# A change to a kernel

A Trainium2 kernel in Tile. Each change is traced through the code before it is run; then its result is given, and at the end why.

## The inputs

From the reference program:

~~~python
D_MODEL = 1024
BATCH = 1
SEQ = 1024
DEPTH = 1
GRID_W = 64
HEAD_DIM = 64
D_MIX = D_MODEL
A_HEADS = 8
A_KV_HEADS = 2
B_HEADS = 8
A_WIDTH = A_HEADS * HEAD_DIM
A_KV_WIDTH = A_KV_HEADS * HEAD_DIM
B_WIDTH = B_HEADS * HEAD_DIM
SPLITS = (A_WIDTH, A_KV_WIDTH, A_KV_WIDTH, A_WIDTH, B_WIDTH, B_WIDTH, B_WIDTH, B_WIDTH)
D_IN = sum(SPLITS)
Q_BLOCK = 128
AXIS_DIM = HEAD_DIM // 2
ROPE_PAIRS = AXIS_DIM // 2
ROPE_THETA = 10000.0
NA_KH = 8
NA_KW = 16
NA_COL_BLOCK = 16
NA_BAND = NA_COL_BLOCK + NA_KW
EPS = 1e-6
kernel_name = "hymba_gqa_axialrope_natten_encoder"
_drawn_inputs = setup_inputs
def setup_inputs(seed: int = 0) -> dict:
    key = jax.random.key(seed)
    ks = jax.random.split(key, 9)
    x = jax.random.normal(ks[0], (BATCH, SEQ, D_MODEL), jnp.float32)
    norm_gain = 1.0 + 0.02 * jax.random.normal(ks[1], (DEPTH, D_MODEL), jnp.float32)
    w_in = jax.random.normal(ks[2], (DEPTH, D_MODEL, D_IN), jnp.float32) * D_MODEL ** -0.5
    q_norm_a = 1.0 + 0.02 * jax.random.normal(ks[3], (DEPTH, HEAD_DIM), jnp.float32)
    k_norm_a = 1.0 + 0.02 * jax.random.normal(ks[4], (DEPTH, HEAD_DIM), jnp.float32)
    na_rpb = 0.02 * jax.random.normal(ks[5], (DEPTH, B_HEADS, 2 * NA_KH - 1, 2 * NA_KW - 1), jnp.float32)
    w_out = jax.random.normal(ks[6], (DEPTH, D_MIX, D_MODEL), jnp.float32) * D_MIX ** -0.5
    final_norm_gain = 1.0 + 0.02 * jax.random.normal(ks[7], (D_MODEL,), jnp.float32)
    return {"x": x, "norm_gain": norm_gain, "w_in": w_in, "q_norm_a": q_norm_a,
            "k_norm_a": k_norm_a, "na_rpb": na_rpb, "w_out": w_out,
            "final_norm_gain": final_norm_gain}
def setup_inputs(seed=0):
    import zlib
    import numpy as np
    out = dict(_drawn_inputs(seed))
    spreads = {}
    factors = {'norm_gain': 8.0,
     'q_norm_a': 8.0,
     'k_norm_a': 8.0,
     'na_rpb': 34.614,
     'final_norm_gain': 8.194}
    for name, (base, spread) in spreads.items():
        noise = np.random.default_rng([zlib.crc32(name.encode()), seed]).standard_normal(out[name].shape)
        drawn = base * np.exp(spread * noise) if base else spread * noise
        out[name] = __import__('jax').numpy.asarray(drawn.astype(out[name].dtype))
    for name, factor in factors.items():
        out[name] = (out[name] * factor).astype(out[name].dtype)
    return out
~~~

## The kernel

This version passes the check below.

~~~python
from contextlib import ExitStack
import numpy as np
import concourse.bass as bass
import concourse.tile as tile
from concourse import mybir
from concourse.bass_isa import ReduceOp
from concourse._compat import with_exitstack
F32 = mybir.dt.float32
F16 = mybir.dt.float16
BF16 = mybir.dt.bfloat16
AF = mybir.ActivationFunctionType
OP = mybir.AluOpType
AX = mybir.AxisListType
PSUM = bass.MemoryType.PSUM
DRAM = bass.MemoryType.DRAM
P = 128
KC = 8
NU = 8
GC = 256
NH = 8
D = 64
NX = 4
ALO = 960
SKEW_A, SKEW_B = 4, 6
FILL_A = [(4, 4.2), (7, 3.4)]
FILL_A_END = 3
FILL_B = [(12, 3.3), (24, 3), (2, 2.5)]
FILL_B_END = 3
LOAD_V_AT = (2, 3, 4, 14, 30, 31, 38, 46)
SPLIT_AT = (39, 55, 56)
SPLIT_DELAY = (1, 2, 1, 3)
NEG = -1.0e38
EPS = 1e-6
LN_P = 14.0 * float(np.log(2.0))
SLOTS = {"both": (16384, 2048, 4), "qc": (24576, 2048, 2), "stg1": (28672, 2048, 3), "stg": (16384, 2048, 8)}
def _place():
    off = 0
    for kind, n, size in (("t", 5, 1536), ("p32", 3, 1536), ("ptb", 6, 1536), ("th", 2, 2048), ("ob", 2, 2048), ("y", 1, 2048)):
        SLOTS[kind] = (off, size, n)
        off += n * size
    assert off <= AREA
AREA = 34816
_place()
KVA, QA, QB, KB, VB, GA, GB = 0, 1, 3, 5, 7, 11, 9
ROW0 = [min(max(r - 4, 0), 8) for r in range(16)]
class Flow:
    POS = ("pre", "mid", "post")
    def __init__(self):
        self.slot = 0
        self.due = {}
        self.queue = []
        self.credit = 0.0
    def at(self, delay, pos, fn, *a):
        self.due.setdefault((self.slot + delay, pos), []).append((fn, a))
    def run(self, pos):
        for fn, a in self.due.pop((self.slot, pos), []):
            fn(*a)
    def add(self, *gens):
        self.queue += gens
    def fill(self, n):
        self.credit += n
        while self.credit >= 1.0 and self.queue:
            try:
                next(self.queue[0])
                self.credit -= 1.0
            except StopIteration:
                self.queue.pop(0)
        if not self.queue:
            self.credit = 0.0
    def step(self, n, first=None, second=None, last=None):
        self.run("pre")
        if first:
            first()
        self.run("mid")
        if second:
            second()
        self.run("post")
        self.fill(n)
        if last:
            last()
        self.slot += 1
@with_exitstack
def kernel_body(ctx: ExitStack, tc: tile.TileContext, x: bass.AP, w: bass.AP, wo: bass.AP,
                              gain_in: bass.AP, gain_out: bass.AP, qk_gain: bass.AP, rpb: bass.AP,
                              rope: bass.AP, colmask: bass.AP, headmask: bass.AP, out: bass.AP):
    nc = tc.nc
    act, dve, pool, pe, sp = nc.scalar, nc.vector, nc.gpsimd, nc.tensor, nc.sync
    one = ctx.enter_context(tc.tile_pool(name="one", bufs=1))
    wraw = ctx.enter_context(tc.tile_pool(name="wraw", bufs=2))
    whl = ctx.enter_context(tc.tile_pool(name="whl", bufs=2))
    tiny = ctx.enter_context(tc.tile_pool(name="tiny", bufs=8))
    ps_s = ctx.enter_context(tc.tile_pool(name="ps_s", bufs=2, space=PSUM))
    ps_v = ctx.enter_context(tc.tile_pool(name="ps_v", bufs=2, space=PSUM))
    ps_p = ctx.enter_context(tc.tile_pool(name="ps_p", bufs=2, space=PSUM))
    dram = ctx.enter_context(tc.tile_pool(name="dram", bufs=1, space=DRAM))
    ctx.enter_context(tc.manual_schedule(engines={pe.engine}))
    fl = Flow()
    at = fl.at
    def dap(t, off, ap):
        return bass.AP(tensor=t.tensor, offset=t.offset + off, ap=ap)
    def rows_of(t, u, width, off, n):
        R, j = divmod(u, 4)
        return dap(t, (R * 512 + j * 16) * width + off, [[64 * width, 8], [width, 16], [1, n]])
    ar = one.tile([P, 17, 512], F32, name="ar").rearrange("p a b -> p (a b)")
    rq = one.tile([P, 9, 512], F32, name="rq").rearrange("p a b -> p (a b)")
    def carve(store, off, shape, dt):
        n = 4 if dt == F32 else 2
        t = store[:, off // 4:off // 4 + int(np.prod(shape)) * n // 4]
        t = t if n == 4 else t.bitcast(dt)
        if len(shape) == 1:
            return t
        names = "abcdef"[:len(shape)]
        return t.rearrange(f"p ({' '.join(names)}) -> p {' '.join(names)}", **dict(zip(names, shape)))
    def area(off, shape, dt):
        return carve(ar, off, shape, dt)
    turn = {}
    def slot(kind, shape, dt):
        off, size, n = SLOTS[kind]
        k = turn[kind] = turn.get(kind, -1) + 1
        return area(off + k % n * size, shape[1:], dt)
    def w4(i, shape, dt, name):
        if i >= 4:
            return area((i - 4) * 4096, shape[1:], dt)
        return one.tile(shape, dt, tag=f"w{i}", name=name)
    def r6(i, shape, dt, name):
        if i >= 2:
            return carve(rq, (i - 2) * 6144, shape[1:], dt)
        return one.tile(shape, dt, tag=f"r{i}", name=name)
    def tn(name, n=1, tag="t"):
        return tiny.tile([P, n], F32, tag=tag, name=name)
    raw, wp, late, x2 = {}, {}, {}, {}
    def load_w(g):
        if g == 15:
            t = x2["a"] = wraw.tile([P, 2, 1024], F32, tag="raw", name="x2a")
            for u in range(2):
                x2[u] = t[:, u]
                load_x2(u)
            return
        raw[g] = wraw.tile([P, KC, GC], F32, tag="raw", name=f"raw{g}")
        if g in gate:
            pool.tensor_copy(raw[g][:, 0, :1], xr[gate[g]][:, 1:])
        pool.dma_start(raw[g], w[g] if g < 13 else wo[g - 13])
    xts, gate = [], {}
    g8 = one.tile([P, 8], F32, name="g8")
    ones = area(0, [P], F32)[:1]
    grow = one.tile([P, 1024], F32, tag="gain", name="gain_i")[:1]
    gain = ps_s.tile([P, 1024], F32, tag="s", name="gain_p")
    dve.memset(ones, 1.0)
    mh = one.tile([P, NU], F32, name="mh")
    pool.memset(mh, -0.5)
    qkg = one.tile([P, 4, D], F32, name="qkg")
    hm = one.tile([P, 2], F32, name="hm")
    def load_x(u):
        xts.append(w4(u % NX, [P, 1024], F32, f"x{u}"))
        (act if u == 0 else sp).dma_start(xts[u], rows_of(x, u, 1024, 0, 1024))
    sp.dma_start(grow, dap(gain_in, 0, [[1024, 1], [1, 1024]]))
    load_x(0)
    sp.dma_start(g8, dap(gain_in, 0, [[8, P], [1, 8]]))
    for c in range(2):
        cs = slice(c * 512, (c + 1) * 512)
        pe.matmul(gain[:, cs], ones, grow[:, cs], start=True, stop=True)
    raw[0] = wraw.tile([P, KC, GC], F32, tag="raw", name="raw0")
    for i in range(2):
        sp.dma_start(raw[0][:, 4 * i:4 * i + 4], w[0, :, 4 * i:4 * i + 4])
    load_x(1)
    raw[1] = wraw.tile([P, KC, GC], F32, tag="raw", name="raw1")
    def load_w1(*cs):
        for i in cs:
            sp.dma_start(raw[1][:, 2 * i:2 * i + 2], w[1, :, 2 * i:2 * i + 2])
    load_w1(*range(2))
    sm = one.tile([P, 96], F32, name="sm")
    S_, RC, EC = 0, 17, 34
    GX, GXI, GQ, GK, SCA = 51, 52, 53, 54, 55
    SCB, NSB, FB, VF = 56, 58, 60, 62
    G2 = 70
    def col(i, n=1):
        return sm[:, i:i + n]
    def scale_gain():
        dve.tensor_reduce(out=col(GX), in_=g8, axis=AX.X, op=OP.max, apply_absolute_value=True)
        pool.partition_all_reduce(col(GXI), col(GX), P, ReduceOp.max)
        dve.tensor_scalar(col(GXI), col(GXI), 1e-30, 2.0 ** -10, op0=OP.max, op1=OP.mult)
        dve.reciprocal(col(GX), col(GXI))
    tabs = one.tile([P, 4, NU, D], F32, tag="klo", name="tabs")
    def tables_in():
        sp.dma_start(qkg, dap(qk_gain, 0, [[0, P], [D, 4], [1, D]]))
        sp.dma_start(hm, headmask)
        for k in range(2):
            sp.dma_start(tabs[:, k], rope[k])
    def tables():
        for k, dst in ((0, GQ), (2, GK)):
            dve.tensor_reduce(out=col(dst), in_=qkg[:, k, :], axis=AX.X, op=OP.max, apply_absolute_value=True)
            dve.tensor_scalar(col(dst), col(dst), 1e-30, 2.0 ** -12, op0=OP.max, op1=OP.mult)
        dve.tensor_tensor(col(SCA), col(GQ), col(GK), op=OP.mult)
        dve.tensor_scalar(col(SCA), col(SCA), 0.125, None, op0=OP.mult)
        for dst in (GQ, GK):
            dve.reciprocal(col(dst), col(dst))
        for k in range(4):
            dve.tensor_scalar(qkg[:, k, :], qkg[:, k, :], col(GQ if k < 2 else GK), None, op0=OP.mult)
    def scale_tab(k):
        pool.tensor_tensor(tabs[:, k], tabs[:, k % 2], qkg[:, k:k + 1, :].to_broadcast([P, NU, D]), op=OP.mult)
    hT = [one.tile([P, KC, 1024], F16, tag=f"hT{i}", name=f"hT{i}") for i in range(2)]
    xhl, xr = {}, {}
    def x_sq(u, e):
        xhl[u] = one.tile([P, 2, 1024], F16, tag=f"m{u % 4}", name=f"xhl{u}")
        xr[u] = tn(f"xs{u}", 2, "xs")
        junk = xhl[u][:, 0].bitcast(BF16)
        if e is act:
            act.activation(junk, xts[u], AF.Square, accum_out=xr[u][:, :1])
        else:
            dve.tensor_tensor_reduce(out=junk, in0=xts[u], in1=xts[u], scale=1.0, scalar=0.0, op0=OP.mult,
                                     op1=OP.add, accum_out=xr[u][:, :1])
    def x_rs(u):
        t = xr[u]
        dve.tensor_scalar(t[:, :1], t[:, :1], 1.0 / 1024, EPS, op0=OP.mult, op1=OP.add)
        pool.tensor_tensor(t[:, 1:], t[:, :1], mh[:, :1], op=OP.pow)
        pool.tensor_tensor(t[:, 1:], t[:, 1:], col(GX), op=OP.mult)
    def x_y(u):
        dve.scalar_tensor_tensor(xts[u], xts[u], xr[u][:, 1:], gain, op0=OP.mult, op1=OP.mult)
        act.activation(xhl[u][:, 0], xts[u], AF.Copy)
        x_t(u, 0)
    def x_lo(u, e):
        e.tensor_tensor(xhl[u][:, 1], xts[u], xhl[u][:, 0], op=OP.subtract)
        x_t(u, 1)
    def x_t(u, i):
        sp.dma_start_transpose(hT[i][:, :, u * P:(u + 1) * P], xhl[u][:, i])
    wss = {}
    def prep_a(g):
        if g < 15:
            t = whl.tile([P, 2, KC, GC], F16, tag="whl", name=f"whl{g}")
        else:
            if g == 15:
                late["w"] = one.tile([P, 2, 2, KC, GC], F16, tag="hT0", name="whl15")
            t = late["w"][:, g - 15]
        wp[g] = (t[:, 0], t[:, 1])
        wss[g] = tn(f"wss{g}", 1, "ws")
        if g:
            act.activation(wp[g][0].bitcast(BF16), raw[g], AF.Square, accum_out=wss[g])
            return
        late["half"] = tn("wssh", 1, "ws")
        act.activation(wp[g][0][:, :4].bitcast(BF16), raw[g][:, :4], AF.Square, accum_out=late["half"])
    def prep_a2(g):
        dve.tensor_tensor_reduce(out=wp[g][0][:, 4:].bitcast(BF16), in0=raw[g][:, 4:], in1=raw[g][:, 4:], scale=1.0,
                                 scalar=late["half"], op0=OP.mult, op1=OP.add, accum_out=wss[g])
    def prep_b(g):
        tot = tn(f"wst{g}", 1, "ws")
        pool.partition_all_reduce(tot, wss[g], P, ReduceOp.add)
        dve.tensor_scalar(wss[g], tot, 2.0 ** -28, 1e-30, op0=OP.mult, op1=OP.add)
        pool.tensor_tensor(col(S_ + g), wss[g], mh[:, :1], op=OP.pow)
    def prep_c(g):
        for i in range(0, KC, KC // 2):
            s = slice(i, i + KC // 2)
            act.activation(wp[g][0][:, s], raw[g][:, s], AF.Copy, scale=col(S_ + g))
    def prep_d(g):
        ready.add(g)
        n = KC if g == 0 else KC // 2
        for i in range(0, KC, n):
            s = slice(i, i + n)
            dve.scalar_tensor_tensor(wp[g][1][:, s], raw[g][:, s], col(S_ + g), wp[g][0][:, s], op0=OP.mult, op1=OP.subtract)
        if g > 1:
            prep_e(g)
        if g == 15:
            load_x2(4)
            load_x2(5)
    ready = set()
    def prep_e(g):
        dve.reciprocal(col(RC + g), col(S_ + g))
        if g < 13:
            dve.tensor_scalar(col(RC + g), col(RC + g), col(GXI), None, op0=OP.mult)
        if g in (KVA, QA, QA + 1):
            t = col(EC + g)
            dve.reciprocal(t, col(RC + g))
            dve.tensor_tensor(t, t, t, op=OP.mult)
            dve.tensor_scalar(t, t, EPS, None, op0=OP.mult)
        if g >= GB and g < 13:
            dve.tensor_scalar(col(G2 + g - GB), col(RC + g), 0.5, None, op0=OP.mult)
        if g == KB + 1:
            fin_scales()
        if g == GB + 1:
            vfac()
    def prep(g):
        d = 0 if g < 4 else 2 if g == 4 else 1 if g < 9 else 1
        at(d + 1, "pre", prep_a, g)
        at(d + 2, "pre", prep_b, g)
        at(d + 3, "pre", prep_c, g)
        at(d + 3, "post", prep_d, g)
        if g + 2 < 17:
            at(d + 4, "pre", load_w, g + 2)
    def fin_scales():
        for hh in range(2):
            t = col(SCB + hh)
            dve.tensor_tensor(t, col(RC + QB + hh), col(RC + KB + hh), op=OP.mult)
            dve.tensor_scalar(t, t, 2.0 ** 28 / 8, None, op0=OP.mult)
            dve.tensor_scalar(col(NSB + hh), t, -1.0, None, op0=OP.mult)
        dve.reciprocal(col(FB, 2), col(SCB, 2))
    def vfac():
        for hh in range(2):
            t = tn(f"vf{hh}", 1, "ws")
            dve.tensor_tensor(t, col(RC + VB + hh), col(G2 + hh), op=OP.mult)
            dve.tensor_scalar(col(VF + 4 * hh, 4), t.to_broadcast([P, 4]), 2.0 ** 14, None, op0=OP.mult)
    def chunks(ops, n):
        for i in range(0, len(ops), n):
            for o in ops[i:i + n]:
                pe.matmul(*o[0], **o[1])
            yield
    def proj_pair(g, up, lhs, evac):
        pt = ps_p.tile([P, 2, GC], F32, tag="pj", name=f"pj{g}_{up}")
        assert g in ready
        hi, lo = wp[g]
        trips = ((0, hi), (0, lo), (1, hi))
        if (g, up) in ((KVA, 0), (QA, 0)):
            seq = [(k, a, b) for a, b in ((0, hi), (1, hi), (0, lo)) for k in range(KC)]
        else:
            seq = [(k, a, b) for k in range(KC) for a, b in trips]
        for i in range(2):
            ops = [((pt[:, i], lhs(a, k, 2 * up + i), b[:, k]), dict(start=n == 0, stop=n == 23))
                   for n, (k, a, b) in enumerate(seq)]
            yield from chunks(ops, 6)
        evac(pt)
    def from_h(a, k, u):
        return hT[a][:, k, u * P:(u + 1) * P]
    kTa = r6(0, [P, NU, 3, P], F16, "kTa")
    va = r6(1, [P, NU, 2, 2, D], F16, "va")
    qTa = [carve(rq, 8192 * i, [NU, 4, P], F16) for i in range(2)]
    def norm_rope(g, up, src, nh, kq, done):
        n = 2 * nh
        s3 = src.rearrange("p a (h d) -> p a h d", d=D)
        if g == KVA:
            both = slot("both", [P, 2, 2, nh, D], F32)
        else:
            both = w4((0, 1, 8, 9)[up] if g == QA + 1 else 4 + up, [P, 2, 2, nh, D], F32, f"qn{g}_{up}")
        qn, t2 = both[:, 0], both[:, 1]
        sq = t2
        t = tiny.tile([P, 2, NU], F32, tag="t8", bufs=4, name=f"nt{g}_{up}")
        def a():
            act.activation(qn, s3, AF.Copy)
            act.activation(sq, s3, AF.Square)
        def b():
            dve.tensor_reduce(out=t[:, 0, :n], in_=sq.rearrange("p a h d -> p (a h) d"), axis=AX.X, op=OP.add)
            dve.tensor_scalar(t[:, 0, :n], t[:, 0, :n], 1.0 / D, col(EC + g), op0=OP.mult, op1=OP.add)
            pool.tensor_tensor(t[:, 1, :n], t[:, 0, :n], mh[:, :n], op=OP.pow)
        def c():
            rs = t[:, 1, :n].rearrange("p (a h) -> p a h", a=2)[:, :, :, None].to_broadcast([P, 2, nh, D])
            dve.tensor_tensor(qn, qn, rs, op=OP.mult)
            C = tabs[:, 2 * kq, 2 * up:2 * up + 2, None, :].to_broadcast([P, 2, nh, D])
            Sn = tabs[:, 2 * kq + 1, 2 * up:2 * up + 2, None, :].to_broadcast([P, 2, nh, D])
            for a0, b0 in ((0, 32), (32, 0)):
                pool.tensor_tensor(t2[:, :, :, a0:a0 + 32], qn[:, :, :, b0:b0 + 32], Sn[:, :, :, a0:a0 + 32],
                                   op=OP.mult)
            qc = slot("qc", [P, 2, nh, D], F32)
            dve.tensor_tensor(qc, qn, C, op=OP.mult)
            pool.tensor_tensor(qn, qc, t2, op=OP.add)
        at(1, "pre", a)
        at(1, "mid", b)
        at(1, "post", c)
        done(qn)
    def qa_gen(hh, up):
        def evac(pt):
            g = QA + hh
            stg = slot("stg1", [P, 2, 4, P], F16)
            a, b = (0, D) if hh == 0 else (D, 0)
            def fin(q):
                at(2, "pre", lambda: act.activation(stg[:, :, :, a:a + D], q, AF.Copy))
                at(2, "mid", lambda: dve.tensor_tensor(stg[:, :, :, b:b + D], q, stg[:, :, :, a:a + D], op=OP.subtract))
                def tr():
                    sp.dma_start_transpose(qTa[hh][:, 2 * up:2 * up + 2].rearrange("p i h t -> p (i h) t"),
                                           stg.rearrange("p i a b -> p (i a b)"))
                at(2, "post", tr)
            norm_rope(g, up, pt, 4, 0, fin)
        yield from proj_pair(QA + hh, up, from_h, evac)
    def kva_gen(up):
        def evac(pt):
            stg = slot("stg1", [P, 2, 3, P], F16)
            vs = pt[:, :, P:].rearrange("p a (h d) -> p a h d", d=D)
            at(1, "pre", lambda: act.activation(va[:, 2 * up:2 * up + 2, :, 0, :], vs, AF.Copy, scale=2.0 ** -14))
            def vlo():
                for i in range(2):
                    dve.scalar_tensor_tensor(va[:, 2 * up + i, :, 1, :], vs[:, i], 2.0 ** -14,
                                             va[:, 2 * up + i, :, 0, :], op0=OP.mult, op1=OP.subtract)
            at(1, "mid", vlo)
            def fin(k):
                def hi():
                    act.activation(stg[:, :, :2, :D], k, AF.Copy)
                    act.activation(stg[:, :, :2, D:], k, AF.Copy)
                at(2, "pre", hi)
                at(2, "mid", lambda: dve.tensor_tensor(stg[:, :, 2, :].rearrange("p a (h d) -> p a h d", d=D), k,
                                                       stg[:, :, :2, :D], op=OP.subtract))
                def tr():
                    sp.dma_start_transpose(kTa[:, 2 * up:2 * up + 2].rearrange("p i a t -> p (i a) t"),
                                           stg.rearrange("p i a b -> p (i a b)"))
                at(2, "post", tr)
            norm_rope(KVA, up, pt[:, :, :P], 2, 1, fin)
        yield from proj_pair(KVA, up, from_h, evac)
    qTb = [[one.tile([P, 4, 4, P], F16, tag=f"q{i}{R}", name=f"qTb{i}{R}") for R in range(2)] for i in range(2)]
    khh = one.tile([P, NH, 1024], F16, tag="khh", name="khh")
    def qb_gen(hh, up):
        def evac(pt):
            stg = slot("stg", [P, 2, 2, 2, 2, D], F16)
            p4 = pt.rearrange("p a (h e d) -> p a h e d", e=2, d=D)
            def hi():
                for e in range(2):
                    act.activation(stg[:, :, :, e, e, :], p4[:, :, :, e, :], AF.Copy, scale=2.0 ** -14)
            def lo():
                for e in range(2):
                    for i in range(2):
                        dve.scalar_tensor_tensor(stg[:, i, :, e, 1 - e, :], p4[:, i, :, e, :], 2.0 ** -14,
                                                 stg[:, i, :, e, e, :], op0=OP.mult, op1=OP.subtract)
                j = 2 * up % 4
                sp.dma_start_transpose(qTb[hh][up // 2][:, j:j + 2].rearrange("p j h t -> p (j h) t"),
                                       stg.rearrange("p i a b c d -> p (i a b c d)"))
            at(1, "pre", hi)
            at(1, "mid", lo)
        yield from proj_pair(QB + hh, up, from_h, evac)
    khs = {}
    def kb_gen(hh, pr, R):
        if "klo" not in late:
            late["klo"] = one.tile([P, 4, 1024], F16, tag="klo", name="klo")
        klo = late["klo"]
        hi, lo = wp[KB + hh]
        pt = ps_p.tile([P, 512], F32, tag="pj", name=f"kb{hh}_{pr}_{R}")
        ops = []
        for k in range(KC):
            for a, b in ((0, hi), (1, hi), (0, lo)):
                mv = hT[a][:, k, R * 512:(R + 1) * 512].rearrange("p (j r c) -> p r j c", j=4, r=8)
                ops.append(((pt, b[:, k, pr * P:(pr + 1) * P], mv),
                            dict(start=len(ops) == 0, stop=len(ops) == 23)))
        yield from chunks(ops, 3)
        if R == 0:
            khs[0] = slot("stg", [P, 1024], F16)
        kt = khs[0]
        cs = slice(R * 512, (R + 1) * 512)
        pp = 2 * hh + pr
        at(1, "pre", lambda: act.activation(kt[:, cs], pt, AF.Copy, scale=2.0 ** -14))
        at(1, "mid", lambda: dve.scalar_tensor_tensor(klo[:, pp, cs], pt, 2.0 ** -14, kt[:, cs],
                                                      op0=OP.mult, op1=OP.subtract))
        if R == 1:
            def cp():
                for e in range(2):
                    for half in range(2):
                        sp.dma_start(khh[half * D:(half + 1) * D, 2 * pp + e], kt[e * D:(e + 1) * D])
            at(1, "post", cp)
    vscr = dram.tile([1024, 2, 512], F16, name="vscr")
    def vb_gen(hh, up):
        def evac(pt):
            stg = slot("stg", [P, 2, 4, 2, D], F16)
            p4 = pt.rearrange("p a (h d) -> p a h d", d=D)
            at(1, "pre", lambda: act.activation(stg[:, :, :, 0, :], p4, AF.Copy, scale=2.0 ** -14))
            def lo():
                for i in range(2):
                    dve.scalar_tensor_tensor(stg[:, i, :, 1, :], p4[:, i], 2.0 ** -14, stg[:, i, :, 0, :],
                                             op0=OP.mult, op1=OP.subtract)
                    sp.dma_start(rows_of(vscr, 2 * up + i, 1024, hh * 512, 512),
                                   stg[:, i].rearrange("p a b c -> p (a b c)"))
            at(1, "mid", lo)
        yield from proj_pair(VB + hh, up, from_h, evac)
    mixA, mixB = {}, {}
    def g_gen(g, up, mix, cols, isb):
        def evac(pt):
            th = slot("th", [P, 2, GC], F32)
            at(1, "pre", lambda: act.activation(th, pt, AF.Tanh, scale=col(G2 + g - GB)))
            m = mix[up][:, :, cols]
            def mul():
                if isb:
                    dve.scalar_tensor_tensor(m, th, 1.0, pt, op0=OP.add, op1=OP.mult)
                    return
                dve.scalar_tensor_tensor(th, th, 1.0, pt, op0=OP.add, op1=OP.mult)
                dve.scalar_tensor_tensor(m, th, col(G2 + g - GB), m, op0=OP.mult, op1=OP.mult)
            at(1, "mid", mul)
            if g == GA + 1 and up < 2:
                for i in range(2):
                    at(SPLIT_DELAY[2 * up + i], "pre", os_a, 2 * up + i)
                    at(SPLIT_DELAY[2 * up + i] + 1, "pre", os_b, 2 * up + i)
                    at(SPLIT_DELAY[2 * up + i] + 1, "post", os_c, 2 * up + i)
            if g == GA + 1 and up == 3:
                at(1, "post", alloc_x2)
        yield from proj_pair(g, up, from_h, evac)
    def group(g, gens):
        def first(gen):
            prep(g + 1)
            yield from gen
        return [first(gens[0]) if g < 16 else gens[0], *gens[1:]]
    pv, sums, pts, hls = {}, {}, {}, {}
    def a_qk(i, hh, u, h):
        s = ps_s.tile([P, 1024], F32, tag="s", name=f"s{hh}_{u}_{h}")
        q = qTa[hh][:, u, h]
        for c in range(2):
            pe.matmul(s[:, c * 512:(c + 1) * 512], q, kTa[:, 4 * c:4 * c + 4, hh], start=True, stop=False)
        r0 = hh * D
        for c in range(2):
            pe.matmul(s[:, c * 512:(c + 1) * 512], q[r0:r0 + D], kTa[r0:r0 + D, 4 * c:4 * c + 4, 2], start=False,
                      stop=True)
        if h == 0:
            sums[hh, u] = tn(f"sum{hh}_{u}", 4, "sum")
        nm = tn(f"nm{hh}_{u}_{h}")
        dve.tensor_reduce(out=nm, in_=s, axis=AX.X, op=OP.max, negate=True)
        pool.tensor_scalar(nm, nm, col(SCA), LN_P, op0=OP.mult, op1=OP.add)
        hl = w4(2 + i % 3, [P, 2, 1024], F16, f"p{hh}_{u}_{h}")
        p32 = w4(i % 2, [P, 1024], F32, f"p32{hh}_{u}_{h}")
        act.activation(hl[:, 0], s, AF.Exp, bias=nm, scale=col(SCA))
        act.activation(p32, s, AF.Exp, bias=nm, scale=col(SCA), accum_out=sums[hh, u][:, h:h + 1])
        hls[hh, u, h] = (hl, p32)
    def a_lo(i, hh, u, h):
        hl, p32 = hls.pop((hh, u, h))
        for e, c in ((dve, slice(0, ALO)), (pool, slice(ALO, 1024))):
            e.tensor_tensor(hl[:, 1, c], p32[:, c], hl[:, 0, c], op=OP.subtract)
        if i % 4 == 3:
            pt = one.tile([P, 16, P], F16, tag="gain", name=f"pt{hh}_{u}_{h}")
        else:
            pt = w4(5 + i % 4, [P, 16, P], F16, "pt")
        sp.dma_start_transpose(pt, hl.rearrange("p a b -> p (a b)"))
        pts[hh, u, h] = pt
    def a_pv(i, hh, u, h):
        if h == 0:
            pv[hh, u] = ps_v.tile([P, 4, 2, D], F32, tag="pv", name=f"pv{hh}_{u}")
        o = pv[hh, u][:, h]
        pt = pts.pop((hh, u, h))
        for kt in range(8):
            if kt:
                pe.matmul(o[:, 0], pt[:, 7 + kt], va[:, kt - 1, hh, 0], start=False, stop=False)
            if kt == 7:
                pe.matmul(o[:, 0], pt[:, 15], va[:, 7, hh, 0], start=False, stop=False)
            pe.matmul(o, pt[:, kt], va[:, kt, hh], start=kt == 0, stop=kt == 7)
        if h == 3:
            def evac():
                sm4 = sums[hh, u]
                dve.reciprocal(sm4, sm4)
                dve.tensor_scalar(sm4, sm4, col(RC + KVA), 2.0 ** 14, op0=OP.mult, op1=OP.mult)
                m = mixA[u // 2][:, u % 2, hh * GC:(hh + 1) * GC].rearrange("p (h d) -> p h d", d=D)
                ot = area(32 * 1024 + (hh * NU + u) % 2 * 1024, [4, D], F32)
                for c, o in ((0, m), (1, ot)):
                    dve.tensor_tensor(o, pv[hh, u][:, :, c], sm4[:, :, None].to_broadcast([P, 4, D]), op=OP.mult)
                pool.tensor_tensor(m, m, ot, op=OP.add)
            at(1, "mid", evac)
    braw = dram.tile([P, 1440], F32, name="braw")
    bscr = dram.tile([P, 1440], F32, name="bscr")
    def gather_bias(c):
        if c == 0:
            sp.dma_start(braw[:, :1], col(EC + QA + 1))
        sp.dma_start(dap(braw, c * 8 * 1440, [[1440, 8], [32, 45], [1, 32]]),
                     dap(rpb, 15 - c, [[45 * 48, 8], [48, 45], [1, 32]]))
    bld = {}
    def bias_a(i):
        cs = slice(i * 480, (i + 1) * 480)
        bld[i] = [slot("stg", [P, 480], F32) for n in "um"]
        pool.dma_start(bld[i][0], braw[:, cs])
        pool.dma_start(bld[i][1], colmask[:, cs])
    def bias_b(i):
        if i == 0:
            t = bld["t"] = one.tile([P, 1], F32, name="fbt")
            dve.tensor_scalar(t, hm[:, :1], col(FB), None, op0=OP.mult)
            dve.scalar_tensor_tensor(t, hm[:, 1:], col(FB + 1), t, op0=OP.mult, op1=OP.add)
        b, m = bld.pop(i)
        dve.scalar_tensor_tensor(b, b, bld["t"], m, op0=OP.mult, op1=OP.add)
        pool.dma_start(bscr[:, i * 480:(i + 1) * 480], b)
    bias = {}
    def new_bias(R, hh):
        bias[R, hh] = r6((2, 0)[hh], [P, 4, 384], F32, f"bias{R}_{hh}")
        pool.memset(bias[R, hh], NEG)
    def load_bias(R, ty, hh, rs=range(8)):
        b = bias[R, hh]
        tt = {0: 2, 1: 1, 2: 0}[ty]
        for r in rs:
            ra = 8 * R + r
            d0 = ROW0[ra] - ra + 7
            o0 = (ROW0[ra] - 4 * R) * 32
            sp.dma_start(b[r * 16:(r + 1) * 16, :, o0:o0 + 256],
                         dap(bscr, hh * 4 * 1440 + tt * 480 + d0 * 32, [[8 * 1440, 16], [1440, 4], [1, 256]]))
    vt = {}
    vn = [0]
    def load_v(R, j):
        t = r6((1, 3, 4)[vn[0] % 3], [P, 3, NH, 2, D], F16, f"v{R}_{j}")
        vn[0] += 1
        bs = min(max(16 * j - 8, 0), 32)
        for c in range(3):
            pool.dma_start(t[:, c].rearrange("p a b c -> p (a b c)"),
                           dap(vscr, ((4 * R + 4 * c) * 64 + bs) * 1024, [[64 * 1024, 4], [1024, 32], [1, 1024]]))
        vt[R, j] = t
    banks = []
    def bank(kind):
        if not banks:
            two = [ps_s.tile([P, 2, 512], F32, tag="s", name=f"sb{i}") for i in range(2)]
            banks.extend(t[:, i] for t in two for i in range(2))
            banks.extend(ps_v.tile([P, 512], F32, tag="pv", name=f"pvb{i}") for i in range(2))
        k = turn[kind] = turn.get(kind, -1) + 1
        return banks[k % 3 if kind == "sb" else 3 + k % 3]
    def b_qk(i, R, j, h):
        u = 4 * R + j
        hh, h4i = divmod(h, 4)
        bs = min(max(16 * j - 8, 0), 32)
        s = bank("sb")[:, :384]
        q = qTb[hh][R][:, j, h4i]
        r0 = (h % 2) * D
        def win(a):
            return a.rearrange("p (r c) -> p r c", c=64)[:, 4 * R:4 * R + 12, bs:bs + 32]
        pe.matmul(s, q, win(khh[:, h]), start=True, stop=False)
        pe.matmul(s, q[r0:r0 + D], win(late["klo"][r0:r0 + D, h // 2]), start=False, stop=True)
        if h == 0:
            sums["b", u] = tn(f"sumb{u}", NH, "sumb")
        t, p32 = slot("t", [P, 384], F32), slot("p32", [P, 384], F32)
        hl = t.bitcast(F16).rearrange("p (a b) -> p a b", a=2)
        mx = tn(f"mx{u}_{h}")
        dve.tensor_tensor_reduce(out=t, in0=s, in1=bias[R, hh][:, h4i], scale=1.0, scalar=-3e38,
                                 op0=OP.add, op1=OP.max, accum_out=mx)
        pool.tensor_scalar(mx, mx, col(NSB + hh), LN_P, op0=OP.mult, op1=OP.add)
        act.activation(p32, t, AF.Exp, bias=mx, scale=col(SCB + hh), accum_out=sums["b", u][:, h:h + 1])
        act.activation(hl[:, 0], t, AF.Exp, bias=mx, scale=col(SCB + hh))
        hls["b", u, h] = (hl, p32)
    def b_lo(i, R, j, h):
        u = 4 * R + j
        hl, t = hls.pop(("b", u, h))
        dve.tensor_tensor(hl[:, 1], t, hl[:, 0], op=OP.subtract)
        pt = slot("ptb", [P, 6, P], F16)
        sp.dma_start_transpose(pt, hl.rearrange("p a b -> p (a b)"))
        pts["b", u, h] = pt
    def b_pv(i, R, j, h):
        u = 4 * R + j
        hh = h // 4
        if h % 4 == 0:
            pv["b", u, hh] = bank("pvb").rearrange("p (h a d) -> p h a d", a=2, d=D)
        o = pv["b", u, hh][:, h % 4]
        pt = pts.pop(("b", u, h))
        v = vt[R, j]
        for c in range(3):
            if c == 2:
                for k in range(3):
                    pe.matmul(o[:, 0], pt[:, 3 + k], v[:, k, h, 0], start=False, stop=False)
            pe.matmul(o, pt[:, c], v[:, c, h], start=c == 0, stop=c == 2)
        if h % 4 == 3:
            def evac():
                s4 = sums["b", u][:, 4 * hh:4 * hh + 4]
                dve.reciprocal(s4, s4)
                dve.tensor_tensor(s4, s4, col(VF + 4 * hh, 4), op=OP.mult)
                ot = slot("ob", [P, 2, 4, D], F32)
                for a in range(2):
                    dve.tensor_tensor(ot[:, a], pv["b", u, hh][:, :, a], s4[:, :, None].to_broadcast([P, 4, D]), op=OP.mult)
                m = mixB[u // 2][:, u % 2, hh * GC:(hh + 1) * GC].rearrange("p (h d) -> p h d", d=D)
                pool.tensor_tensor(ot[:, 0], ot[:, 0], ot[:, 1], op=OP.add)
                pool.tensor_tensor(m, m, ot[:, 0], op=OP.mult)
            at(1, "mid", evac)
    mT, rws, osp = {}, {}, {}
    def mixed(u):
        return mixA[u // 2][:, u % 2], mixB[u // 2][:, u % 2]
    def os_a(u):
        t = rws[u] = tn(f"os{u}", 4, "os")
        hl = one.tile([P, 2, 1024], F16, tag=f"q{u % 2}0", name=f"mhl{u}")
        osp[u] = [hl[:, 0], hl[:, 1]]
        for i, m in enumerate(mixed(u)):
            act.activation(osp[u][0][:, i * 512:(i + 1) * 512].bitcast(BF16), m, AF.Square, accum_out=t[:, i:i + 1])
        dve.tensor_tensor(t[:, 0:1], t[:, 0:1], t[:, 1:2], op=OP.add)
        dve.tensor_scalar(t[:, 0:1], t[:, 0:1], 2.0 ** -30, 1e-36, op0=OP.mult, op1=OP.add)
        pool.tensor_tensor(t[:, 2:3], t[:, 0:1], mh[:, :1], op=OP.pow)
    def os_b(u):
        t, (hi, lo) = rws[u], osp[u]
        for i, m in enumerate(mixed(u)):
            act.activation(hi[:, i * 512:(i + 1) * 512], m, AF.Copy, scale=t[:, 2:3])
        dve.reciprocal(t[:, 3:4], t[:, 2:3])
        for i, m in enumerate(mixed(u)):
            c = slice(i * 512, (i + 1) * 512)
            dve.scalar_tensor_tensor(lo[:, c], m, t[:, 2:3], hi[:, c], op0=OP.mult, op1=OP.subtract)
    def os_c(u):
        mT[u] = [m.bitcast(F16).rearrange("p (a b) -> p a b", b=P) for m in mixed(u)]
        for k in range(2):
            sp.dma_start_transpose(mT[u][k], osp[u][k])
    def alloc_x2():
        c = one.tile([P, 2, 2, 1024], F32, tag="hT1", name="x2b")
        raw[15] = c[:, 0].rearrange("p a (b c) -> p (a b) c", c=GC)
        for u in range(2, NU):
            x2[u] = x2["a"][:, u - 6] if u > 5 else c[:, int(u < 4), u % 2]
        for u in (2, 3):
            pool.tensor_copy(x2[u][:, :1], rws[3][:, 3:4])
            load_x2(u)
        pool.dma_start(raw[15], wo[2])
    def load_x2(u):
        pool.dma_start(x2[u], rows_of(x, u, 1024, 0, 1024))
    def out_gen(jobs, done=()):
        pt = ps_p.tile([P, 2, GC], F32, tag="pj", name=f"po{jobs[0][0]}_{jobs[0][1]}")
        rw = tn(f"rw{jobs[0][0]}_{jobs[0][1]}", 2, "rw")
        for i, (u, g) in enumerate(jobs):
            dve.tensor_tensor(rw[:, i:i + 1], rws[u][:, 3:4], col(RC + g), op=OP.mult)
            assert g in ready
            hi, lo = wp[g]
            seq = [(mT[u][a][:, k], b[:, k]) for k in range(KC) for a, b in ((0, hi), (0, lo), (1, hi))]
            yield from chunks([((pt[:, i], l, r), dict(start=n == 0, stop=n == 23))
                               for n, (l, r) in enumerate(seq)], 6)
        def add():
            for i, (u, g) in enumerate(jobs):
                cs = slice((g - 13) * GC, (g - 12) * GC)
                dve.scalar_tensor_tensor(x2[u][:, cs], pt[:, i], rw[:, i:i + 1], x2[u][:, cs], op0=OP.mult, op1=OP.add)
        at(1, "mid", add)
        for u, h in done:
            at(1, "post", fin_a, u, h)
            if h:
                at(1, "post", fin_b, u)
    fts = {}
    def fin_a(u, h):
        if h == 0:
            fts[u] = (tn(f"of{u}", 4, "of"), slot("y", [P, 2, 512], BF16))
        t, y = fts[u]
        act.activation(y[:, h], x2[u][:, h * 512:(h + 1) * 512], AF.Square, accum_out=t[:, h:h + 1])
    def fin_b(u):
        t = fts[u][0]
        dve.tensor_tensor(t[:, 2:3], t[:, 0:1], t[:, 1:2], op=OP.add)
        dve.tensor_scalar(t[:, 2:3], t[:, 2:3], 1.0 / 1024, EPS, op0=OP.mult, op1=OP.add)
        pool.tensor_tensor(t[:, 3:], t[:, 2:3], mh[:, :1], op=OP.pow)
        for h in range(2):
            cs = slice(h * 512, (h + 1) * 512)
            dve.scalar_tensor_tensor(x2[u][:, cs], x2[u][:, cs], t[:, 3:], gout[:, cs], op0=OP.mult, op1=OP.mult)
            (act if u == 7 and h else sp).dma_start(rows_of(out, u, 1024, h * 512, 512), x2[u][:, cs])
        if u < 2:
            load_x2(u + 6)
    UP = range(4)
    PAIR = 8.0
    with tc.manual_schedule(engines={act.engine, dve.engine, pool.engine, sp.engine}):
        x_sq(0, act)
        scale_gain()
        prep_a(0)
        load_w1(2, 3)
        x_rs(0)
        x_y(0)
        prep_a2(0)
        prep_b(0)
        x_sq(1, act)
        prep_c(0)
        x_rs(1)
        load_x(2)
        x_lo(0, dve)
        x_y(1)
        load_x(3)
        prep_a(1)
        x_lo(1, pool)
        prep_d(0)
        tables_in()
        x_sq(2, act)
        load_x(4)
        prep_b(1)
        x_rs(2)
        load_x(5)
        prep_e(0)
        prep_c(1)
        x_sq(3, act)
        x_y(2)
        x_rs(3)
    x_y(3)
    x_lo(3, dve)
    x_sq(4, act)
    tables()
    scale_tab(2)
    x_rs(4)
    x_y(4)
    x_lo(4, dve)
    x_lo(2, dve)
    x_sq(5, act)
    x_rs(5)
    load_x(6)
    scale_tab(0)
    x_y(5)
    prep_d(1)
    x_sq(6, act)
    x_lo(5, dve)
    x_rs(6)
    x_y(6)
    x_lo(6, dve)
    load_x(7)
    scale_tab(3)
    x_sq(7, dve)
    prep_e(1)
    gate[2] = 6
    scale_tab(1)
    x_rs(7)
    x_y(7)
    load_w(2)
    gate[3] = 5
    x_lo(7, dve)
    load_w(3)
    first = [kva_gen(up) for up in UP], group(1, [qa_gen(0, up) for up in UP])
    fl.add(*[gen for two in zip(*first) for gen in two], *group(2, [qa_gen(1, up) for up in UP]))
    for p in range(12):
        fl.step(PAIR)
    for c in range(16):
        at(16 + 3 * c // 4, "post", gather_bias, c)
    fl.add(*group(3, [qb_gen(0, up) for up in UP]))
    fl.add(*group(4, [qb_gen(1, up) for up in UP]))
    fl.add(*group(5, [kb_gen(0, pr, R) for pr in range(2) for R in range(2)]))
    fl.add(*group(6, [kb_gen(1, pr, R) for pr in range(2) for R in range(2)]))
    def bias_gen():
        for i in range(3):
            at(2 * i + 1, "pre", bias_a, i)
            at(2 * i + 2, "post", bias_b, i)
        at(8, "pre", new_bias, 0, 0)
        at(9, "pre", load_bias, 0, 0, 0)
        return
        yield
    fl.add(bias_gen())
    fl.add(*group(7, [vb_gen(0, up) for up in UP]))
    fl.add(*group(8, [vb_gen(1, up) for up in UP]))
    for up in UP:
        mixA[up] = one.tile([P, 2, 512], F32, tag=f"m{up}", name=f"mA{up}")
    def run_units(units, skew, qk, lo, pvf, n, hooks=None, drain=True):
        m = len(units)
        for i in range(m + (skew if drain else 0)):
            first = (lambda: qk(i, *units[i])) if i < m else None
            second = (lambda: lo(i - 1, *units[i - 1])) if 1 <= i <= m else None
            last = (lambda: pvf(i - skew, *units[i - skew])) if i >= skew else None
            if hooks:
                hooks(i)
            fl.step(n(i), first, second, last)
    ua = [(hh, u, h) for hh in range(2) for u in range(NU) for h in range(4)]
    def rates(head, rest):
        per = [r for n, r in head for _ in range(n)]
        return lambda i: per[i] if i < len(per) else rest
    n_head = sum(n for n, _ in FILL_A)
    mid = (6 * 32 - sum(n * r for n, r in FILL_A) - FILL_A_END * SKEW_A) / (64 - n_head) + 0.02
    run_units(ua, SKEW_A, a_qk, a_lo, a_pv, rates(FILL_A + [(64 - n_head, mid)], FILL_A_END))
    fl.fill(1000)
    gout = one.tile([P, 1024], F32, tag="gain", name="gain_o")
    sp.dma_start(gout, dap(gain_out, 0, [[0, P], [1, 1024]]))
    for up in UP:
        mixB[up] = w4(up, [P, 2, 512], F32, f"mB{up}")
    fl.add(*group(9, [g_gen(9, up, mixB, slice(0, GC), True) for up in UP]))
    fl.add(*group(10, [g_gen(10, up, mixB, slice(GC, 512), True) for up in UP]))
    fl.add(*group(11, [g_gen(11, up, mixA, slice(0, GC), False) for up in UP]))
    fl.add(*group(12, [g_gen(12, up, mixA, slice(GC, 512), False) for up in UP]))
    ub = [(R, j, h) for R in range(2) for js in ((0,), (1, 2), (3,)) for h in range(NH) for j in js]
    steps = [(R, ty, hh) for R in range(2) for ty in range(3) for hh in range(2)]
    ends = {}
    for k, (R, j, h) in enumerate(ub):
        ends[R, {0: 0, 1: 1, 2: 1, 3: 2}[j], h // 4] = k
    def hooks(i):
        for n, st in enumerate(steps):
            if ends[st] == i - 1 and n + 2 < len(steps):
                R, ty, hh = steps[n + 2]
                if (R, ty) == (1, 0):
                    new_bias(R, hh)
                for q in range(3):
                    at(q, "post", load_bias, R, ty, hh, range(3 * q, min(3 * q + 3, 8)))
        if i == 0:
            new_bias(0, 1)
            load_bias(0, 0, 1)
        if i in LOAD_V_AT:
            load_v(*divmod(LOAD_V_AT.index(i), 4))
    for g in range(13, 17):
        fl.add(*group(g, [out_gen([(2 * up, g), (2 * up + 1, g)],
                                  [(2 * up + i, (g - 14) // 2) for i in range(2)] if g % 2 == 0 else ())
                          for up in range(2)]))
    def out_row(u):
        last = ([out_gen([(u, 15), (u, 16)], [(u, 1)])] if u < NU - 1 else
                [out_gen([(u, 15)]), out_gen([(u, 16)], [(u, 1)])])
        return out_gen([(u, 13), (u, 14)], [(u, 0)]), *last
    def hooks2(i):
        hooks(i)
        for u, k in zip((4, 5, 6), SPLIT_AT):
            if i - SKEW_B == k:
                at(1, "pre", os_a, u)
                at(2, "pre", os_b, u)
                at(3, "pre", os_c, u)
    fl.add(*out_row(4))
    run_units(ub, SKEW_B, b_qk, b_lo, b_pv, rates(FILL_B, FILL_B_END), hooks2)
    fl.step(0)
    os_a(7)
    os_b(7)
    while fl.queue:
        fl.step(PAIR)
    os_c(7)
    for u in range(5, NU):
        fl.add(*out_row(u))
        while fl.queue:
            fl.step(PAIR)
    for _ in range(3):
        fl.step(0)
def _columns():
    perm = np.array([a * 32 + h * 16 + i for h in range(2) for a in range(2) for i in range(16)])
    qa = np.concatenate([h * 64 + perm for h in range(8)])
    ka = 512 + np.concatenate([h * 64 + perm for h in range(2)])
    va = np.arange(640, 768)
    seg = lambda a: np.arange(a, a + 512)
    cols = np.concatenate([ka, va, qa, seg(1280), seg(1792), seg(2304), seg(2816), seg(768)])
    return cols, perm
def _shape_tables():
    t = np.arange(1024)
    inv = (10000.0 ** (-np.arange(16, dtype=np.float32) * np.float32(2.0 / 32))).astype(np.float32)
    ang = np.concatenate([(t // 64).astype(np.float32)[:, None] * inv, (t % 64).astype(np.float32)[:, None] * inv], 1)
    c, s = np.cos(ang).astype(np.float32), np.sin(ang).astype(np.float32)
    cos = np.concatenate([c, c], 1)
    sin = np.concatenate([-s, s], 1)
    order = t.reshape(2, 8, 4, 16).transpose(0, 2, 1, 3).reshape(8, 128)
    rope = np.stack([a[order].transpose(1, 0, 2) for a in (cos, sin)])
    cm = np.zeros((16, 8, 3, 15, 32), np.float32)
    for ty, j in ((0, 3), (1, 1), (2, 0)):
        bs = min(max(16 * j - 8, 0), 32)
        for c in range(16):
            cc = 16 * j + c
            st = min(max(cc - 8, 0), 48)
            kc = bs + np.arange(32)
            cm[c, :, ty] = np.where((kc >= st) & (kc < st + 16), 0.0, NEG)[None, None, :]
    hm = np.zeros((16, 8, 2), np.float32)
    hm[:, :4, 0] = 1.0
    hm[:, 4:, 1] = 1.0
    return np.ascontiguousarray(rope, dtype=np.float32), cm.reshape(128, 1440), hm.reshape(128, 2)
def _layout(x, norm_gain, w_in, q_norm_a, k_norm_a, na_rpb, w_out, final_norm_gain):
    cols, perm = _columns()
    rope, cm, hm = _shape_tables()
    swap = np.concatenate([perm[32:], perm[:32]])
    w = np.asarray(w_in)[0][:, cols].reshape(8, 128, 13, 256).transpose(2, 1, 0, 3)
    wo = np.asarray(w_out)[0].reshape(8, 128, 4, 256).transpose(2, 1, 0, 3)
    q, k = np.asarray(q_norm_a)[0], np.asarray(k_norm_a)[0]
    wide = np.pad(np.asarray(na_rpb)[0], ((0, 0), (0, 0), (16, 16)))
    rpb = np.stack([wide[:, :, o:o + 47] for o in (0, 8, 16)], axis=1)
    rpb = np.pad(rpb, ((0, 0), (0, 0), (0, 0), (0, 1)))
    return {
        "x": np.asarray(x)[0], "w": w, "wo": wo, "gain_in": np.asarray(norm_gain)[0],
        "gain_out": np.asarray(final_norm_gain), "qk_gain": np.stack([q[perm], q[swap], k[perm], k[swap]]),
        "rpb": rpb, "rope": rope, "colmask": cm, "headmask": hm,
    }
_INS = ["x", "w", "wo", "gain_in", "gain_out", "qk_gain", "rpb", "rope", "colmask", "headmask"]
_OUTS = [((1, 1024, 1024), "float32")]
def kernel(**inputs):
    import concourse.bacc as _bacc
    import concourse.tile as _tile
    from concourse import mybir as _mybir
    from concourse.bass_utils import run_bass_kernel_spmd as _run
    laid = _layout(**inputs)
    nc = _bacc.Bacc("TRN2", target_bir_lowering=False, num_devices=1)
    arrays, args = {}, []
    for name in _INS:
        a = np.ascontiguousarray(laid[name])
        arrays[f"in_{name}_dram"] = a
        args.append(nc.dram_tensor(f"in_{name}_dram", a.shape, _mybir.dt.from_np(a.dtype), kind="ExternalInput").ap())
    for i, (shape, dtype) in enumerate(_OUTS):
        dt = _mybir.dt.from_np(np.dtype(dtype))
        args.append(nc.dram_tensor(f"out_{i}_dram", shape, dt, kind="ExternalOutput").ap())
    args[-1] = args[-1][0]
    with _tile.TileContext(nc, schedule_with_timeline_sim=True) as tc:
        kernel_body(tc, *args)
    r = _run(nc, [arrays], core_ids=[0])
    return r.results[0]["out_0_dram"]
~~~

## The check

Each version is built for the chip and then run in the instruction-level simulator with its race detector on. The run must end, and the outputs must be finite and agree with the reference within bounds. A version can fail by a data race, a semaphore race, a deadlock, NaN or inf, wrong values, a read of memory that it has not written, or a refusal by the build. The simulator fills memory that was never written with NaN and refuses most reads of bytes that still belong to an earlier tile. Tile gives a tile its slot at its first write; tiles of one tag take their slots in the order in which the code first writes them, while other ready work may be reordered; a deadlock over slots is found when the kernel is built.

## Change 1, to the kernel above

~~~diff
--- before.py
+++ after.py
@@ -3,7 +3,6 @@
 import concourse.bass as bass
 import concourse.tile as tile
 from concourse import mybir
-from concourse.bass_isa import ReduceOp
 from concourse._compat import with_exitstack
 F32 = mybir.dt.float32
 F16 = mybir.dt.float16
@@ -141,7 +140,6 @@
             pool.tensor_copy(raw[g][:, 0, :1], xr[gate[g]][:, 1:])
         pool.dma_start(raw[g], w[g] if g < 13 else wo[g - 13])
     xts, gate = [], {}
-    g8 = one.tile([P, 8], F32, name="g8")
     ones = area(0, [P], F32)[:1]
     grow = one.tile([P, 1024], F32, tag="gain", name="gain_i")[:1]
     gain = ps_s.tile([P, 1024], F32, tag="s", name="gain_p")
@@ -155,7 +153,6 @@
         (act if u == 0 else sp).dma_start(xts[u], rows_of(x, u, 1024, 0, 1024))
     sp.dma_start(grow, dap(gain_in, 0, [[1024, 1], [1, 1024]]))
     load_x(0)
-    sp.dma_start(g8, dap(gain_in, 0, [[8, P], [1, 8]]))
     for c in range(2):
         cs = slice(c * 512, (c + 1) * 512)
         pe.matmul(gain[:, cs], ones, grow[:, cs], start=True, stop=True)
@@ -176,8 +173,7 @@
     def col(i, n=1):
         return sm[:, i:i + n]
     def scale_gain():
-        dve.tensor_reduce(out=col(GX), in_=g8, axis=AX.X, op=OP.max, apply_absolute_value=True)
-        pool.partition_all_reduce(col(GXI), col(GX), P, ReduceOp.max)
+        dve.tensor_reduce(out=col(GXI), in_=gain, axis=AX.X, op=OP.max, apply_absolute_value=True)
         dve.tensor_scalar(col(GXI), col(GXI), 1e-30, 2.0 ** -10, op0=OP.max, op1=OP.mult)
         dve.reciprocal(col(GX), col(GXI))
     tabs = one.tile([P, 4, NU, D], F32, tag="klo", name="tabs")
@@ -223,6 +219,9 @@
         x_t(u, 1)
     def x_t(u, i):
         sp.dma_start_transpose(hT[i][:, :, u * P:(u + 1) * P], xhl[u][:, i])
+    ahead = []
+    def proj_tile(name):
+        return ahead.pop(0) if ahead else ps_p.tile([P, 2, GC], F32, tag="pj", name=name)
     wss = {}
     def prep_a(g):
         if g < 15:
@@ -242,9 +241,9 @@
         dve.tensor_tensor_reduce(out=wp[g][0][:, 4:].bitcast(BF16), in0=raw[g][:, 4:], in1=raw[g][:, 4:], scale=1.0,
                                  scalar=late["half"], op0=OP.mult, op1=OP.add, accum_out=wss[g])
     def prep_b(g):
-        tot = tn(f"wst{g}", 1, "ws")
-        pool.partition_all_reduce(tot, wss[g], P, ReduceOp.add)
-        dve.tensor_scalar(wss[g], tot, 2.0 ** -28, 1e-30, op0=OP.mult, op1=OP.add)
+        pt = ahead.append(proj_tile(f"wt{g}")) or ahead[-1]
+        pe.matmul(pt[:, 0, :1], mh[:, :1].to_broadcast([P, P]), wss[g], start=True, stop=True)
+        dve.tensor_scalar(wss[g], pt[:, 0, :1], -2.0 ** -27, 1e-30, op0=OP.mult, op1=OP.add)
         pool.tensor_tensor(col(S_ + g), wss[g], mh[:, :1], op=OP.pow)
     def prep_c(g):
         for i in range(0, KC, KC // 2):
@@ -280,7 +279,7 @@
     def prep(g):
         d = 0 if g < 4 else 2 if g == 4 else 1 if g < 9 else 1
         at(d + 1, "pre", prep_a, g)
-        at(d + 2, "pre", prep_b, g)
+        at(d + 2, "post", prep_b, g)
         at(d + 3, "pre", prep_c, g)
         at(d + 3, "post", prep_d, g)
         if g + 2 < 17:
@@ -303,7 +302,7 @@
                 pe.matmul(*o[0], **o[1])
             yield
     def proj_pair(g, up, lhs, evac):
-        pt = ps_p.tile([P, 2, GC], F32, tag="pj", name=f"pj{g}_{up}")
+        pt = proj_tile(f"pj{g}_{up}")
         assert g in ready
         hi, lo = wp[g]
         trips = ((0, hi), (0, lo), (1, hi))
@@ -416,7 +415,7 @@
             late["klo"] = one.tile([P, 4, 1024], F16, tag="klo", name="klo")
         klo = late["klo"]
         hi, lo = wp[KB + hh]
-        pt = ps_p.tile([P, 512], F32, tag="pj", name=f"kb{hh}_{pr}_{R}")
+        pt = proj_tile(f"kb{hh}_{pr}_{R}").rearrange("p a b -> p (a b)")
         ops = []
         for k in range(KC):
             for a, b in ((0, hi), (1, hi), (0, lo)):
@@ -672,7 +671,7 @@
     def load_x2(u):
         pool.dma_start(x2[u], rows_of(x, u, 1024, 0, 1024))
     def out_gen(jobs, done=()):
-        pt = ps_p.tile([P, 2, GC], F32, tag="pj", name=f"po{jobs[0][0]}_{jobs[0][1]}")
+        pt = proj_tile(f"po{jobs[0][0]}_{jobs[0][1]}")
         rw = tn(f"rw{jobs[0][0]}_{jobs[0][1]}", 2, "rw")
         for i, (u, g) in enumerate(jobs):
             dve.tensor_tensor(rw[:, i:i + 1], rws[u][:, 3:4], col(RC + g), op=OP.mult)
@@ -731,14 +730,17 @@
         tables_in()
         x_sq(2, act)
         load_x(4)
-        prep_b(1)
         x_rs(2)
         load_x(5)
         prep_e(0)
-        prep_c(1)
         x_sq(3, act)
         x_y(2)
         x_rs(3)
+    gens = [kva_gen(up) for up in UP], group(1, [qa_gen(0, up) for up in UP])
+    fl.add(*[gen for two in zip(*gens) for gen in two], *group(2, [qa_gen(1, up) for up in UP]))
+    fl.step(PAIR)
+    prep_b(1)
+    prep_c(1)
     x_y(3)
     x_lo(3, dve)
     x_sq(4, act)
@@ -771,9 +773,7 @@
     gate[3] = 5
     x_lo(7, dve)
     load_w(3)
-    first = [kva_gen(up) for up in UP], group(1, [qa_gen(0, up) for up in UP])
-    fl.add(*[gen for two in zip(*first) for gen in two], *group(2, [qa_gen(1, up) for up in UP]))
-    for p in range(12):
+    for p in range(11):
         fl.step(PAIR)
     for c in range(16):
         at(16 + 3 * c // 4, "post", gather_bias, c)
~~~

### Trace

1. The diff, in order.
 - The `ReduceOp` import goes.
 - `g8` and its DMA go.
 - `scale_gain` reduces `gain`, a two-bank PSUM tile of `ps_s`, into `col(GXI)`.
 - New: `ahead` and `proj_tile`, over tag `pj` in `ps_p` (2 slots, one 2 KiB bank each).
 - `prep_b` sums `wss[g]` over partitions by a matmul into column 0 of a `pj` tile and drops the tile `tot` of tag `ws`.
 - `prep_b` moves from "pre" to "post" of slot d+2.
 - `proj_pair`, `kb_gen` and `out_gen` take tiles from `proj_tile`.
 - `prep_b(1)` and `prep_c(1)` move behind the manual block and behind one `fl.step(PAIR)`; the later loop runs 11 steps instead of 12.

2. Names. `ReduceOp` was used only in the two removed `partition_all_reduce` calls, and `g8` only in the removed reduce. `ahead` and `proj_tile` are defined before any generator or `prep_b` runs. `gens`, `UP`, `PAIR`, `group`, `kva_gen` and `qa_gen` all exist before the moved `fl.add`. No name dangles.

3. `scale_gain`. Who writes `gain`? `pe.matmul(gain[:, cs], ones, grow[:, cs], start=True, stop=True)` for c=0,1 fills all 1024 columns on 128 partitions. `ones` has one row and 128 columns, so each partition holds the whole gain row. The maximum along the free axis is therefore the global maximum that the all-reduce gave. The reduce has one PSUM input, which VectorE may read. `col(GX)` is then written by `reciprocal`, ahead of its first reader, `x_rs(0)`. The value matches the old one.

4. Arithmetic of `prep_b`. `mh` holds -0.5 in every row. `mh[:, :1].to_broadcast([P, P])` is a [128,128] stationary operand with element step 0; `wss[g]` is a [128,1] moving operand, both fp32 in SBUF. Out is `pt[:, 0, :1]`, shape [128,1], in PSUM. The result is -0.5·sum, and times -2^-27 it is 2^-28·sum, the old constant. So the argument of `pow` stays positive and no NaN arises. The partition dim steps one row; the zero step is on the free dim. The Trainium skill takes an operand as a start address plus step/count pairs and names no bar on a zero step here; some risk of a build refusal stays.

5. Accumulation bits. The small matmul sets the bit for column 0 of the bank. The tile then goes to a projection, whose first matmul per half has `start=n == 0`. The Trainium skill's PSUM page says `first_mm` clears the bits of the whole bank and overwrites. The -0.5·sum cannot leak into a projection. Could it fall inside an open group? `proj_tile` either makes a new tile or pops one that no generator holds, so the small matmul never lands in a bank with an open projection. The DVE read of column 0 precedes the projection's write as a WAR on the same tile, which Tile waits for.

6. `ahead.append(proj_tile(...)) or ahead[-1]`: the argument is evaluated first. With `ahead` empty a new tile is appended; `append` returns None, so `ahead[-1]` is that tile. With one waiting, it is popped and put back. The length never exceeds 1.

7. Start-up. `prep_b(0)` makes wt0 (slot 0). Its matmul follows the gain matmuls on PE and needs `wss[0]` from `prep_a2(0)`, issued just above. In `fl.step(PAIR)` at slot 0, `kva_gen(0)` pops wt0; `assert g in ready` holds since `prep_d(0)` ran inside the block. It reads hT for u=0,1; `x_lo(0, dve)` and `x_lo(1, pool)` with their transposes stand earlier. Eight yields spend the credit, so `evac` is not reached and `tables()` is not needed yet. `prep_b(1)` then makes wt1 in slot 1, free until now. `prep_c(1)` follows and `prep_d(1)` comes before the next step, so `qa_gen(0,0)` in slot 1 finds 1 in `ready`, pops wt1 and calls `prep(2)`. The slot count reaches 12 after 1+11 steps, so the `gather_bias` offsets are as before.

8. Is there a slot deadlock at wt2? `prep_b(2)` runs in slot 2 "post". wt1 holds the finished, unevacuated qa tile. wt0's `evac` ran in slot 1's fill, so its readers (`va` copy and norm_rope `a` at "pre", `vlo` at "mid") are issued in slot 2 before "post". The PE write of wt2 waits for readers that stand before it in the code and need no later PE work. With "pre" the `vlo` reader would have come behind; the move to "post" closes this. Slot 2's fill evacuates wt1 and `kva_gen(1)` pops wt2.

9. Middle trip. In the A phase a fill gives only a few credits per slot and a tile takes 8, so at most one tile is evacuated per fill. Even at `PAIR` a residual below 1 allows 8 yields, hence one evacuation where each tile takes 8. All evacuation readers of `pt` are at delay 1 "pre" or "mid": norm_rope `a`, the `va` copy and `vlo` in qa and kva, `hi`/`lo` in qb, vb and kb, `th` and `mul` in g_gen, `add` in out_gen. So at any "post" the older tile's reads are issued. `fl.fill(1000)` calls no `prep_b` within itself.

10. PE order against `prep_a(g)`. `prep_a(g)` may wait for group g-2's matmuls to release the `whl` slot; `prep(g)` is called at the start of group g-1, after all g-2 matmuls are issued on PE. For g=15, `hT0` is released by group 12, which is issued before group 14 begins. The new PE matmul thus waits only on earlier PE work and on weight loads queued slots before. No cycle forms.

11. Last trip. `prep(16)` is called at group 15's start, with `prep_b` three slots later; `prep_b(15)` lies a group (16 yields at about 3) earlier, so its tile is consumed in between. Were it still waiting, it would be reused after a tracked read. `prep_c` stays at d+3 "pre", after d+2 "post", and `prep_d` at d+3 "post", so `col(S_+g)` is written before it is read.

12. `kb_gen`: `rearrange("p a b -> p (a b)")` of [P,2,256] gives the old [P,512] in one bank. Its two readers take the same column order. Tag `ws` loses a tile per group, which only lowers slot pressure; SBUF shrinks by `g8`.

13. Weighing. No certain fault was found. The riskiest new access is the early first write of a `pj` slot in `prep_b`, closed by `at(d + 2, "post", prep_b, g)` standing behind the "pre" and "mid" evacuation reads. The residual doubt is a refusal of the zero-step fp32 stationary operand, or a slot cycle under reordering. The forecast is a pass.

Verdict before the run: it passes the check (chance of passing: 82 in 100).

### Result

The version deadlocked.

~~~text
DeadlockException: Deadlock detected!
Tile x2b_6181 (needed by I-6186, InstDMACopy from kernel.py::670) is waiting for a slot of tag 'hT1' of pool 'one' (bufs=1); all of that tag's slots are held by hT1_105.
Tile raw4_588 (needed by I-589, InstDMACopy from kernel.py::141) is waiting for a slot of tag 'raw' of pool 'wraw' (bufs=2); all of that tag's slots are held by raw2_323, raw3_328.
Tile whl2_383 (needed by I-385, InstActivation from kernel.py::236) is waiting for a slot of tag 'whl' of pool 'whl' (bufs=2); all of that tag's slots are held by whl0_124, whl1_158.
Tile bias0_1_4423 (needed by I-4424, InstMemset from kernel.py::556) is waiting for a slot of tag 'r0' of pool 'one' (bufs=1); all of that tag's slots are held by kTa_106.
If the tiles on a line above must be live at the same time, raise bufs= for their tag or give some of them another tag.
  line 931, in kernel: with _tile.TileContext(nc, schedule_with_timeline_sim=True) as tc:
~~~

## Trying a fix

The third message line names the root: `whl2`, first written by the activation in `prep_a(2)`, finds both `whl` slots held by `whl0` and `whl1`. Groups 0 and 1 are interleaved, eight chunks per step. `qa_gen(0, 0)` calls `prep(2)` in slot 1, so `prep_b(2)` puts its new `pe.matmul` in slot 3 "post". The last `whl0` matmul, from `kva_gen(3)`, is issued only in slot 6's fill. PE keeps code order: that matmul stands behind one needing `wss[2]`, hence `whl2`, hence `whl0` released. The lines on `raw4`, `x2b` and `bias0_1` follow from the stall. Step 10's claim fails for g=2 alone among the groups that take a `whl` slot. `prep_b(2)` must come after slot 6 and `prep_d(2)` before slot 8's fill; a delay of 4 in `prep` gives exactly that and keeps the PE sum.

~~~diff
--- before.py
+++ after.py
@@ -278,5 +278,5 @@
             vfac()
     def prep(g):
-        d = 0 if g < 4 else 2 if g == 4 else 1 if g < 9 else 1
+        d = 4 if g == 2 else 0 if g < 4 else 2 if g == 4 else 1 if g < 9 else 1
         at(d + 1, "pre", prep_a, g)
         at(d + 2, "post", prep_b, g)
~~~

`prep_b(2)` now stands in slot 7 "post", behind every `whl0` matmul. Its bank comes from `qa_gen(0, 2)`, whose readers are issued in slot 7 "pre". `prep_d(2)` in slot 8 "post" meets the assert of `qa_gen(1, 0)`. Load 4 moves to slot 9, before group 4 needs it. Groups 2 to 12 are not interleaved. Left over are a PSUM slot cycle later, or trouble with the zero-step operand, which the simulator has not run yet. Chance of passing: 83 in 100.

The patched version passed the check.

The run confirms that the build finds no slot cycle and that the zero-step operand passes the check; the patched version was not run on a chip. The patch cures the fault: the sum still runs on PE. It gives up an overlap, since `qa_gen(0, 3)` now stands behind a matmul that waits for `prep_a(2)`. Another place to mend is the zipped order in `fl.add`, changed so that all four `kva_gen` projections are issued before `prep_b(2)`; moving `kva_gen(3)` alone would leave other readers of `whl0` behind that matmul. No run here tries it.

## Why change 1 failed

The rule comes from the code: under `tc.manual_schedule(engines={pe.engine})` PE work keeps code order, so a PE instruction may wait only for a slot whose PE readers stand before it. In the first kernel `prep_a(2)` waited for the same release of `whl0`, but the sum was `pool.partition_all_reduce`, off PE, so PE ran on through the projections and freed the slot.

On a chip. The build stops while the instructions are being ordered, so no program exists and nothing reaches a chip.

The trace in hindsight. Step 10 went wrong: "`prep(g)` is called at the start of group g-1, after all g-2 matmuls are issued on PE." For g=2 this is false. Listing the generators per slot beside `at(d + 2, "post", prep_b, g)` would have shown three of the four `kva_gen` projections still to come when `prep(2)` is called.

Step 8 asked about a deadlock only over `pj` slots and never followed `wss[2]` back to its `whl` tile. It also misdated `prep_b(2)`: scheduled from slot 1 with d=0, it runs in slot 3 "post", not slot 2. So `kva_gen(1)` takes a fresh `pj` tile in slot 2, and `qa_gen(0, 1)` would have popped wt2. Step 13 ranked that access as closed on this wrong count. In the patched version `prep_b(2)` runs in slot 7 "post", and `qa_gen(0, 3)` pops wt2.

To carry over. When work moves onto an engine kept in code order, follow each of its inputs back to the tile slot it waits for, and check that every reader holding that slot on the same engine is issued earlier, especially where generators of two groups are interleaved.
